# A change to a kernel

A Trainium2 kernel in raw Bass. Each change is traced through the code before it is run; then its result is given, and at the end why.

## The inputs

From the reference program:

~~~python
D_MODEL = 2048
BATCH = 1
SEQ = 256
DEPTH = 1
DEC_BATCH = 8
DEC_SEQ = 4
PAST_LEN = 1024
PAGE_SIZE = 128
GLA_HEADS = 4
GLA_DK = D_MODEL // 16
GLA_DV = D_MODEL // 8
GLA_GATE_RANK = 16
GLA_TAU = 16.0
GLA_CHUNK = 32
FOX_HEADS = 8
FOX_DH = D_MODEL // 16
Q_BLOCK = 128
N_GROUPS = 4
EXPERTS_PER_GROUP = 4
N_EXPERTS = N_GROUPS * EXPERTS_PER_GROUP
TOP_K_IN_GROUP = 2
D_EXPERT = D_MODEL // 4
RMS_EPS = 1e-6
GLA_KW = GLA_HEADS * GLA_DK
GLA_VW = GLA_HEADS * GLA_DV
FOX_W = FOX_HEADS * FOX_DH
IN_SPLIT = (GLA_KW, GLA_KW, GLA_VW, GLA_VW, GLA_GATE_RANK, FOX_W, FOX_W, FOX_W, FOX_HEADS, D_MODEL, D_MODEL)
D_IN = sum(IN_SPLIT)
kernel_name = 'hybrid_gla_fox_hmoe_step'
~~~

The reference program's inputs, by name, type and shape:

~~~text
x_prompt: float32 [1, 256, 2048]
x_sample: float32 [8, 4, 2048]
cache_k: float32 [1, 80, 128, 8, 128]
cache_v: float32 [1, 80, 128, 8, 128]
cache_logf: float32 [1, 80, 128, 8]
state_gla: float32 [1, 8, 4, 128, 256]
page_table: int32 [8, 8]
c_prompt: float32 [1, 2048]
c_sample: float32 [8, 2048]
w_ada: float32 [1, 2048, 12288]
b_ada: float32 [1, 12288]
g_norm1: float32 [1, 2048]
g_norm2: float32 [1, 2048]
g_final: float32 [2048]
w_in: float32 [1, 2048, 10264]
w_a2: float32 [1, 16, 512]
b_a: float32 [1, 512]
b_f: float32 [1, 8]
g_gla_norm: float32 [1, 256]
w_up_a: float32 [1, 1024, 2048]
w_up_b: float32 [1, 1024, 2048]
w_out: float32 [1, 2048, 2048]
w_grp: float32 [1, 2048, 4]
b_grp: float32 [1, 4]
w_exp: float32 [1, 2048, 16]
b_exp: float32 [1, 16]
w_gate_e: float32 [1, 16, 2048, 512]
w_up_e: float32 [1, 16, 2048, 512]
w_down_e: float32 [1, 16, 512, 2048]
~~~

## The kernel

This version passes the check below. Parts that the changes do not touch are left out, as marked.

~~~python
from contextlib import ExitStack
import concourse.bass as bass
from concourse import mybir
ALU = mybir.AluOpType
ACT = mybir.ActivationFunctionType
AX = mybir.AxisListType
F32 = mybir.dt.float32
I32 = mybir.dt.int32
P = 128
D = 2048
KT = D // P
TP = 256
DB, DT = 8, 4
TS = DB * DT
T = TP + TS
NC = 1 + DB
H_A, DV = 4, 256
VB = DV // P
H_B = 8
PAST, PAGE = 1024, 128
NPG = PAST // PAGE
NG, EG = 4, 4
NE = NG * EG
FE = D // 4
TT = 96
NT = T // TT
W = 64
NWIN = NE + (2 * T - NE) // W + 2
NROW = 2 * T + W
EPS = 1e-6
SCALE = float(P) ** -0.5
BIG = 1e30
N_SMALL = 10
SLOTS = 6
SLOT = 4096
COL_QB = 2 * 512 + 2 * 1024 + 16
COL_LRA = COL_QB - 16
COL_FB = COL_QB + 3 * 1024
COL_GA = COL_FB + 8
COL_GB = COL_GA + D
LEVELS = (64, 32, 16, 8, 4, 2, 1)
STEPS = {
# ... lines 43 to 56 left out
def ds(i, n):
    return bass.ds(i, n)
def build(nc, io, out):
    with ExitStack() as ctx:
        made = {}
        def sem(name):
            if name not in made:
                made[name] = ctx.enter_context(nc.semaphore(name))
            return made[name]
        reached = {name: 0 for name in STEPS}
        def step(name):
            for engine, names in STEPS.items():
                if name in names:
                    return sem(engine), names.index(name) + 1
        def reach(name):
            s, n = step(name)
            engine = [e for e, names in STEPS.items() if name in names][0]
            assert n == reached[engine] + 1, name
            reached[engine] = n
            return s
        def sb(name, shape, dt=F32):
            return ctx.enter_context(nc.sbuf_tensor(name, shape, dt))
# ... lines 79 to 101 left out
        h_rows = nc.dram_tensor("h_rows", [T, D], F32).ap()
        x_kept = nc.dram_tensor("x_kept", [P, KT * T], F32).ap()
        gates_kept = nc.dram_tensor("gates_kept", [P, 2 * KT * T], F32).ap()
        entries = nc.dram_tensor("entries", [W * NWIN, 4], F32).ap()
        r_rows = nc.dram_tensor("r_rows", [DB * H_B * NPG, PAGE], F32).ap()
        y_rows = nc.dram_tensor("y_rows", [2 * NROW, D // 2], F32).ap()
        ps = ctx.enter_context(nc.psum_tensor("ps", [P, 8, 512], F32))
        def slot(s):
            return ring[:, (s % SLOTS) * SLOT:(s % SLOTS + 1) * SLOT]
        def ztile(i, n=1):
            return z[:, i * T:(i + n) * T].rearrange("p (n t) -> p n t", t=T)
        qa, ka, va, ra = ztile(0, 4), ztile(4, 4), ztile(8, 8), ztile(16, 8)
        qb, kb, vb = ztile(24, 8), ztile(32, 8), ztile(40, 8)
# ... lines 115 to 122 left out
        xflat = xT[:, :, :].rearrange("p k t -> p (k t)")
# ... lines 124 to 129 left out
        wk = ring[:, 4 * SLOT:6 * SLOT]
# ... lines 131 to 135 left out
        def level_pair(n):
            return buf3[2 * (n % 2)], buf3[2 * (n % 2) + 1]
# ... lines 138 to 152 left out
        def state_of(b):
            first, _, o = states[(0, 0, 0, 0, 1, 1, 2, 2)[b]]
            return o[:, (b - first) * 1024:(b - first + 1) * 1024].rearrange("p (h v) -> p h v", h=H_A)
# ... lines 156 to 159 left out
        w3 = z[:, 8 * T:24 * T]
# ... lines 161 to 164 left out
        st_p = w3[:, 3640:3640 + 16]
        kbS = work2[0:TS, 0:1024]
        vbS = work2[0:TS, 1024:2048]
        ktR = wk[:, 0:8 * 512].rearrange("p (n t) -> p n t", n=8)
        pS = wk[:, 4096:4096 + 2 * 1056].rearrange("p (g n) -> p g n", g=2)
        r_rep = z[:, 32 * T:32 * T + 2 * PAST].rearrange("p (g n) -> p g n", g=2)
        pE = z[:, 32 * T + 2 * PAST:32 * T + 2 * PAST + 2 * 1056].rearrange("p (g n) -> p g n", g=2)
        pTS = w3[:, 1280:3328].rearrange("p (g n t) -> p g n t", g=2, n=8)
        pTN = w3[0:TS, 3328:3584].rearrange("p (g t) -> p g t", g=2)
        o_all = w3[:, 4300:4556].rearrange("p (g t) -> p g t", g=2)
# ... lines 175 to 180 left out
        after = rstd[:, 0:P]
        st_s = w3[:, 200:232]
        hflat = hT[:, :, :].rearrange("p k t -> p (k t)")
        def sig(g):
            return hflat[:, g % 2 * 8 * T:(g % 2 + 1) * 8 * T]
# ... lines 186 to 188 left out
        before = z[0:TT, 13600:13600 + TT]
# ... lines 190 to 217 left out
        ADA, WIN, UP, WOUT = 2, 18, 42, 50
        MOE = WOUT + 8
        EXTRA = DB
        LATER = 8
        def place(n):
            later = LATER if n >= UP and n % SLOTS < 2 else 0
            return n // SLOTS - (1 if n % SLOTS < 2 else 0) + later
        def freed(n):
            return place(n) + 1 + (EXTRA if n >= UP and n % SLOTS < 4 else 0)
        def freed_for_pages(s):
            return place(UP + s) + 1
        def filled(n):
            return 16 * (place(n) + 1)
        def used(n, turn):
            return sem(f"ring_free{n % SLOTS}"), turn + (freed(n) + 1)
        def later_place(m):
            return place(UP + m % 2) - LATER + m // 2
        def key_bank(n):
            return 5 if n == 15 else 4 + n % 3
        def key_bank_copied(n):
            before_n = [m for m in range(n - 16, n) if key_bank(m % 16) == key_bank(n)][-1]
            return before_n % 2, 8 + before_n // 2 + 1
        block = ctx.enter_context(nc.Block())
        @block.sync
        def _(sp):
            sp.dma_start(c_in[0:1, :], io["c_prompt"]).then_inc(sem("c_loaded"), 16)
            sp.dma_start(c_in[1:NC, :], io["c_sample"]).then_inc(sem("c_loaded"), 16)
            def load(dst, src):
                sp.dma_start(dst, src).then_inc(sem("small_loaded"), 16)
# ... lines 247 to 273 left out
            def store_gate(j):
                sp.wait_ge(sem("gate_copied"), j + 1)
                sp.dma_start(gates_kept[:, j * T:(j + 1) * T], stage[j % 3]).then_inc(sem(f"gate_kept{j % 3}"), 16)
# ... lines 277 to 286 left out
            def gates_back(g):
                for part in range(2):
                    sp.dma_start(sig(g)[:, part * 4 * T:(part + 1) * 4 * T],
                                 gates_kept[:, (part * KT + 4 * g) * T:(part * KT + 4 * g + 4) * T]).then_inc(sem(f"gates_back{g % 2}"), 16)
            def pages(b, s):
                name = ("cache_k", "cache_v")[s // 2]
                for n in range(4):
                    pg = sp.value_load(ptab[0:1, ds(b * NPG + (s % 2 * 4 + n), 1)], min_val=0, max_val=io["cache_k"].shape[1] - 1)
                    if n == 0:
                        if s == 2:
                            sp.wait_ge(*step("gla_scratch_free"))
                        sp.wait_ge(sem(f"ring_free{s}"), b + freed_for_pages(s))
                    sp.dma_start(slot(s)[:, n * 1024:(n + 1) * 1024],
                                 io[name][0, ds(pg, 1)].rearrange("a p h d -> (a p) (h d)")).then_inc(sem(f"kv_full{s}"), 16)
            pages(0, 0)
            pages(0, 1)
# ... lines 303 to 305 left out
            gates_back(1)
            with sp.Fori(0, DB - 1) as b:
                pages(b + 1, 0)
                pages(b, 2)
                pages(b, 3)
                pages(b + 1, 1)
            pages(DB - 1, 2)
            pages(DB - 1, 3)
            for n in range(8):
                if n == 4:
                    sp.wait_ge(*step("work_free"))
                if n == 6:
                    sp.wait_ge(sem("merged"), 1 + 4)
                    gates_back(2)
                sp.wait_ge(sem(f"ring_free{(UP + n) % SLOTS}"), freed(UP + n))
                src = io[("w_up_a", "w_up_b")[n % 2]][0, :, n // 2 * 512:(n // 2 + 1) * 512]
                sp.dma_start(slot(UP + n).rearrange("p (k n) -> p k n", k=8),
                             src.rearrange("(k p) n -> p k n", p=P)).then_inc(sem(f"ring_full{(UP + n) % SLOTS}"), 16)
            sp.wait_ge(sem("merged"), 1 + 8)
            gates_back(3)
            for n in range(8):
                j, q = n // 2, n % 2
                sp.wait_ge(sem(f"ring_free{(WOUT + n) % SLOTS}"), freed(WOUT + n))
                src = io["w_out"][0, q * 8 * P:(q + 1) * 8 * P, j * 512:(j + 1) * 512]
                sp.dma_start(slot(WOUT + n).rearrange("p (k n) -> p k n", k=8),
                             src.rearrange("(k p) n -> p k n", p=P)).then_inc(sem(f"ring_full{(WOUT + n) % SLOTS}"), 16)
            def expert(e, turn):
                for n in range(6):
                    s = (MOE + n) % SLOTS
                    sp.wait_ge(sem(f"ring_free{s}"), turn + freed(MOE + n))
                    if n < 4:
                        src = io[("w_gate_e", "w_up_e")[n % 2]][0, ds(e, 1)].rearrange("a (p k) n -> p (a k n)", p=P)[:, n // 2 * SLOT:(n // 2 + 1) * SLOT]
                    else:
                        src = io["w_down_e"][0, ds(e, 1)].rearrange("a (p k) n -> p (a k n)", p=P)[:, (n - 4) * SLOT:(n - 3) * SLOT]
                    sp.dma_start(slot(s), src).then_inc(sem(f"ring_full{s}"), 16)
# ... lines 341 to 366 left out
        def _(pool):
# ... lines 368 to 399 left out
            pool.dma_start(x_kept, xflat).then_inc(sem("x_kept"), 16)
# ... lines 401 to 403 left out
            pool.wait_ge(sem("x_kept"), 16)
# ... lines 405 to 441 left out
            for first, n, o in states:
                pool.dma_start(out["gla_sample"][0, first:first + n].rearrange("b h k v -> k b h v"),
                               o.rearrange("p (b h v) -> p b h v", b=n, h=H_A)).then_inc(sem("state_stored"), 16)
            pool.wait_ge(*step("ra_sig"))
            pool.tensor_tensor(sig8, ra, sig8, ALU.mult).then_inc(sem("gate_a_ready"), 1)
# ... lines 447 to 459 left out
            pool.tensor_tensor(oaT, oaT, sig8, ALU.mult)
            pool.drain()
            pool.sem_inc(sem("oa_final"), 1)
            pool.wait_ge(sem("state_stored"), 48)
            pool.dma_start(xflat, x_kept).then_inc(sem("x_back"), 16)
            pool.wait_ge(*step("s_new_copied"))
            r_heads = r_rows.rearrange("(m n) k -> m (n k)", n=NPG)
            for g in range(2):
                for j in range(DT):
                    pool.dma_start(r_rep[j:P:DT, g, :], r_heads[32 * g:32 * g + 32, :]).then_inc(sem(f"r_rep_full{g}"), 16)
            pool.wait_ge(*step("ob_ready"))
            pool.iota(iota_pos[:, :], pattern=[[1, T]], base=0, channel_multiplier=0, allow_small_or_imprecise_dtypes=True)
            pool.affine_select(out=before, in_=ones[0:TT, 0:TT], compare_op=ALU.is_gt, fill=0.0, base=0,
                               pattern=[[1, TT]], channel_multiplier=-1)
            for s in range(4):
# ... lines 475 to 488 left out
            for c in range(NT):
                for s in range(2):
                    pool.indirect_dma_start(entries, bass.IndirectOffsetOnAxis(ap=pos_i[:, 2 * c + s:2 * c + s + 1], axis=0),
                                            entry[:, c, s, :], None).then_inc(sem("entries_put"), 16)
            def gather(w):
                pool.tensor_copy(take, listed_i[0:W, ds(2 * w, 1)])
                pool.drain()
                pool.indirect_dma_start(hg, None, h_rows, bass.IndirectOffsetOnAxis(ap=take, axis=0)).then_inc(sem("hg_full"), 16)
# ... lines 497 to 513 left out
            pool.wait_ge(sem("state_stored"), 48)
            pool.wait_ge(sem("kv_stored"), 6 * 16)
        @block.tensor
        def _(pe):
            def mm(o, lhsT, rhs, start, stop, free=False):
                return nc.tensor.matmul(o, lhsT, rhs, start=start, stop=stop, skip_group_check=free)
            def release(name, count, *slots):
                pe.wait_ge(sem(name), count)
                for s in slots:
                    pe.sem_inc(sem(f"ring_free{s % SLOTS}"), 1)
            def tr(o, i):
                n = i.shape[0]
                return nc.tensor.transpose(o, i, ident[0:n, 0:n])
# ... lines 527 to 548 left out
            def turn(section, row, bank):
                pe.wait_ge(sem("mod_row_ready"), section + 1)
                for jt in range(4):
                    last = tr(ps[:, bank, jt * P:(jt + 1) * P], mod_row[:, row, jt * P:(jt + 1) * P])
                last.then_inc(sem("mod_turned"), 1)
# ... lines 554 to 760 left out
            for i in range(H_B + 1):
# ... lines 762 to 775 left out
                if i >= 1:
# ... lines 777 to 792 left out
                    last.then_inc(sem("fox_pv"), 1)
            pe.wait_ge(sem("fox_out"), H_B)
            for g in range(2):
                for c in range(4):
# ... lines 797 to 800 left out
            last.then_inc(reach("s_new_ready"), 1)
            pe.wait_ge(*step("s_new_copied"))
            pe.wait_ge(sem("gate_copied"), 32)
            def turn_keys(b, r):
                g, half = r % 2, r // 2
                if g == 0:
                    pe.wait_ge(sem(f"kv_full{half}"), b * 64 + 64)
                for c in range(4):
                    n = 4 * r + c
                    e, count = key_bank_copied(n)
                    pe.wait_ge(sem(f"kt_copied{e}"), b * 8 + count)
                    w = slot(half)
                    for pgi in range(4):
                        last = tr(ps[:, key_bank(n), pgi * PAGE:(pgi + 1) * PAGE],
                                  w[:, pgi * 1024 + (4 * g + c) * P:pgi * 1024 + (4 * g + c + 1) * P])
                    last.then_inc(sem("kt_turned_s"), 1)
                if g == 1:
                    release("kt_turned_s", b * 16 + 4 * (r + 1), half)
            def score(b, r):
                g, half = r % 2, r // 2
                pe.wait_ge(sem("kt_copied0"), b * 8 + (8 + 2 * (r + 1)))
                pe.wait_ge(sem("kt_copied1"), b * 8 + (8 + 2 * (r + 1)))
                for c in range(4):
                    last = mm(ps[32 * c:32 * c + 32, 2 * g + half, :], qb[:, 4 * g + c, TP:T], ktR[:, 4 * (r % 2) + c, :], True, True)
                last.then_inc(sem("s_scored"), 1)
            def sample_sequence(b, more):
                score(b, 0)
                turn_keys(b, 2)
                score(b, 1)
                turn_keys(b, 3)
                score(b, 2)
                score(b, 3)
                if more:
                    turn_keys(b + 1, 0)
                    turn_keys(b + 1, 1)
                pe.wait_ge(sem("o_all_ready"), b + 1)
                for g in range(2):
                    pe.wait_ge(sem("s_prob"), b * 2 + (g + 1))
                    for q in range(2):
                        for n in range(4):
                            last = tr(ps[:, 2 * g + q, n * P:(n + 1) * P], pE[:, g, (4 * q + n) * P:(4 * q + n + 1) * P])
                        last.then_inc(sem("pt_turned"), 1)
                pe.wait_ge(sem("kt_copied0"), b * 8 + (20 if more else 15))
                for g in range(2):
                    last = tr(ps[0:TS, 4, g * P:(g + 1) * P], pE[:, g, PAST:PAST + TS])
                last.then_inc(sem("pt_turned"), 1)
                for s in (2, 3):
                    pe.wait_ge(sem(f"kv_full{s}"), b * 64 + 64)
                for g in range(2):
                    pe.wait_ge(sem("pt_copied0"), b * 3 + (1 + 2 * g))
                    pe.wait_ge(sem("pt_copied1"), b * 2 + (g + 1))
                    for n in range(NPG):
                        for c in range(4):
                            h = 4 * g + c
                            v = slot(2 + n // 4)[:, (n % 4) * 1024 + h * P:(n % 4) * 1024 + (h + 1) * P]
                            mm(ps[32 * c:32 * c + 32, 7, g * P:(g + 1) * P], pTS[:, g, n, 32 * c:32 * c + 32], v, n == 0, False)
                    if g == 0:
                        pe.wait_ge(sem("pt_copied0"), b * 3 + 3)
                        pe.sem_inc(sem("pt_seen"), 1)
                    for c in range(4):
                        h = 4 * g + c
                        last = mm(ps[32 * c:32 * c + 32, 7, g * P:(g + 1) * P], pTN[:, g, 32 * c:32 * c + 32],
                                  vbS[:, h * P:(h + 1) * P], False, True)
                last.then_inc(sem("o_b_ready"), 1)
                release("o_b_ready", b + 1, 2, 3)
            turn_keys(0, 0)
            turn_keys(0, 1)
            with pe.Fori(0, DB - 1) as b:
                sample_sequence(b, True)
            sample_sequence(DB - 1, False)
            pe.wait_ge(sem("o_all_ready"), DB + 1)
            for g in range(2):
                last = tr(ps[:, 0, g * P:(g + 1) * P], o_all[:, g, :])
# ... lines 874 to 876 left out
            for n in range(32):
# ... lines 878 to 886 left out
                if t == 3:
                    release("up_tile", n + 1, at)
            pe.wait_ge(sem("merged"), 17)
            for n in range(KT):
                j, t = n // 4, n % 4
# ... lines 892 to 962 left out
            def turn_rows():
                for k in range(KT):
                    last = tr(ps[:, 1 + k // 8, (k % 8) * W:(k % 8 + 1) * W], hg.rearrange("t (p k) -> t k p", k=KT)[:, k, :])
                last.then_inc(sem("hs_turned"), 1)
# ... lines 967 to 1005 left out
        def _(act):
            def f(o, i, func, **kw):
                return nc.scalar.activation(o, i, func, **kw)
# ... lines 1009 to 1024 left out
            def win_round(i):
                for n in range(1, 12, 2):
                    act.wait_ge(sem("win_tile"), i * 12 + (n + 1))
                    f(z[:, ds(i * (12 * T) + n * T, T)], ps[:, n % 6, 0:T], ACT.Copy).then_inc(sem("win_bank_free1"), 1)
                    if n == 11:
                        act.wait_ge(sem("mod_summed"), i + 3)
                        act.wait_ge(sem("mod_turned"), i + 2)
                        f(mod_row[:, 2, :], ps[:, 7, :], ACT.Copy).then_inc(sem("mod_row_ready"), 1)
# ... lines 1033 to 1036 left out
            def keep_gates(*tiles):
                for j in tiles:
                    act.wait_ge(sem("gate_tile"), j + 1)
                    if j >= 3:
                        act.wait_ge(sem(f"gate_kept{j % 3}"), 16 * (j // 3))
                    f(stage[j % 3], ps[:, 7 - j % 2, 0:T], ACT.Copy).then_inc(sem("gate_copied"), 1)
# ... lines 1043 to 1083 left out
                             accum_out=st_p[:, 8 + 4 * (h % 2) + q:8 + 4 * (h % 2) + q + 1])
                last.then_inc(sem("fox_exp"), 1)
                keep_gates(*((), (26,), (27,), (), (28,), (29,), (30,), (31,))[h])
            def copy_keys(b, used, *batches):
                for n in batches:
                    act.wait_ge(sem("kt_turned_s"), b * 16 + (n + 1))
                    if used is not None:
                        act.wait_ge(sem("s_scored"), used)
                    f(ktR[:, 4 * (n // 4 % 2) + n % 4, :], ps[:, key_bank(n), :], ACT.Copy).then_inc(sem("kt_copied1"), 1)
            def sample_sequence(b, more):
                copy_keys(b, b * 4 + 1, 9, 11)
                copy_keys(b, b * 4 + 2, 13, 15)
                for g in range(2):
                    act.wait_ge(sem("s_max"), b * 2 + (g + 1))
                    f(pE[:, g, :], pS[:, g, :], ACT.Exp, scale=-1.0, bias=st_s[:, 4 * g:4 * g + 1],
                      accum_out=st_s[:, 24 + g:25 + g]).then_inc(sem("s_prob"), 1)
                    if more and g == 0:
                        copy_keys(b + 1, b * 4 + 3, 1)
                if more:
                    copy_keys(b + 1, b * 4 + 3, 3)
                    copy_keys(b + 1, b * 4 + 4, 5, 7)
                for g in range(2):
                    act.wait_ge(sem("pt_turned"), b * 5 + (2 * g + 2))
                    f(pTS[:, g, 4:8, :], ps[:, 2 * g + 1, :].rearrange("p (n t) -> p n t", n=4), ACT.Copy).then_inc(sem("pt_copied1"), 1)
            act.wait_ge(sem("oa_final"), 1)
            copy_keys(0, None, 1, 3, 5, 7)
            with act.Fori(0, DB - 1) as b:
                sample_sequence(b, True)
            sample_sequence(DB - 1, False)
            for g in range(4):
                act.wait_ge(sem(f"gates_back{g % 2}"), 32 * (g // 2 + 1))
                f(sig(g), sig(g), ACT.Sigmoid).then_inc(sem("gate_sig"), 1)
            act.wait_ge(sem("merged"), 17)
            act.dma_start(wrt[:, :, 0:4], io["w_grp"][0].rearrange("(k p) n -> p k n", p=P)).then_inc(sem("router_loaded"), 16)
            act.dma_start(wrt[:, :, 4:20], io["w_exp"][0].rearrange("(k p) n -> p k n", p=P)).then_inc(sem("router_loaded"), 16)
# ... lines 1119 to 1123 left out
            for k in range(KT):
                act.wait_ge(sem("h2_scaled"), k + 1)
                f(hT[:, k, 0:TP], hT[:, k, 0:TP], ACT.Identity, bias=modT[:, 48 + k, 0:1]).then_inc(sem("h2_shifted"), 1)
            for n in range(12):
                act.wait_ge(sem("htok_turned"), n + 1)
                f(hTok[:, n // 4, (n % 4) * 512:(n % 4 + 1) * 512], ps[0:TT, 2 + n % 4, :], ACT.Copy).then_inc(sem("htok_copied"), 1)
            act.wait_ge(sem("rt_shifted"), 1)
            f(rt[:, 400:412], rt[:, 400:412], ACT.Exp).then_inc(sem("rt_exp"), 1)
            act.wait_ge(sem("rt_shifted"), 2)
            f(rt[:, 420:423], rt[:, 420:423], ACT.Exp).then_inc(sem("rt_exp"), 1)
# ... lines 1134 to 1141 left out
            def copy_rows(n):
                act.wait_ge(sem("hs_turned"), n)
                for a in range(2):
                    last = f(hs[:, 8 * a:8 * a + 8, :], ps[:, 1 + a, :].rearrange("p (k t) -> p k t", t=W), ACT.Copy)
                last.then_inc(sem("hs_ready"), 1)
# ... lines 1147 to 1155 left out
            for c in range(3):
                n = P if c < 2 else TS
                act.wait_ge(sem("x3_ready"), c + 1)
                f(y_b[0:n, c, :], y_a[0:n, c, :], ACT.Square, accum_out=tok_ss[0:n, c:c + 1]).then_inc(sem("x3_squared"), 1)
                act.wait_ge(sem("x3_squared"), c + 1)
                f(tok_rs[0:n, c:c + 1], tok_ss[0:n, c:c + 1], ACT.Sqrt, scale=1.0 / D, bias=eps_col[0:n]).then_inc(sem("x3_root"), 1)
        @block.vector
        def _(v):
            def tt(o, a, b, op):
                return nc.vector.tensor_tensor(o, a, b, op)
            def tsc(o, a, s1, s2, op0, op1=None):
                return nc.vector.tensor_scalar(o, a, s1, s2, op0) if op1 is None else nc.vector.tensor_scalar(o, a, s1, s2, op0, op1)
            def stt(o, a, s, b, op0, op1):
                return nc.vector.scalar_tensor_tensor(out=o, in0=a, scalar=s, in1=b, op0=op0, op1=op1)
            def copy(o, a):
                return nc.vector.tensor_copy(o, a)
            for name, n in (("late_free0", 1), ("late_free1", 1), ("win_bank_free0", 3), ("win_bank_free1", 3),
                            ("up_bank_free", 8), ("gate_up_read", 1),
                            ("merged", 1), ("o_all_ready", 1), ("kt_copied0", 8), ("kt_copied1", 8),
                            *((f"ring_free{s}", 1) for s in range(SLOTS)),
                            ("y_bank_free", 1), ("y_out_free", 1)):
                v.sem_inc(sem(name), n)
# ... lines 1178 to 1193 left out
            def add_bias(section, bank):
                v.wait_ge(sem("mod_turned"), section + 1)
                at = section * KT
                at = slice(at, at + KT) if isinstance(section, int) else ds(at, KT)
                o = modT[:, at, :].rearrange("p (c t) n -> p t c n", c=4)
                s = ps[:, bank, :].rearrange("p (t c n) -> p t c n", t=4, c=4)[:, :, :, 0:NC]
                bias = vcol[:, at].rearrange("p (c t) -> p t c", c=4).unsqueeze(3).to_broadcast([P, 4, 4, NC])
                tt(o, s, bias, ALU.add).then_inc(sem("mod_ready"), 1)
# ... lines 1202 to 1220 left out
            def win_round(i):
                for n in range(0, 12, 2):
                    v.wait_ge(sem("win_tile"), i * 12 + (n + 1))
                    copy(z[:, ds(i * (12 * T) + n * T, T)], ps[:, n % 6, 0:T]).then_inc(sem("win_bank_free0"), 1)
                add_bias(i + 2, 6)
# ... lines 1226 to 1315 left out
            def halves(n):
                b = LEVELS[n]
                tm = T if b <= 2 else TP
                ql, kl = level_pair(n)
                return [a[:, :, 0:tm].rearrange("p h (n two t) -> p h n two t", two=2, t=b) for a in (cum, ql, kl, qa, ka)]
            def exponents(n):
                b = LEVELS[n]
                cv, qv, kv, _, _ = halves(n)
                if n >= 2:
                    v.wait_ge(sem("level_scored"), n - 1)
                for h in range(H_A):
                    ref = cv[:, h, :, 0, b - 1:b].to_broadcast([P, (T if b <= 2 else TP) // (2 * b), b])
                    tt(qv[:, h, :, 1, :], cv[:, h, :, 1, :], ref, ALU.subtract)
                    last = tt(kv[:, h, :, 0, :], ref, cv[:, h, :, 0, :], ALU.subtract)
                last.then_inc(sem("level_rel"), 1)
# ... lines 1331 to 1367 left out
            v.sem_inc(reach("kt_copied"), 1)
# ... lines 1369 to 1386 left out
            def mask_keys(b):
                tsc(kms[b % 2], ktS, own_seq[0:TS, b:b + 1], None, ALU.mult).then_inc(sem("km_ready"), 1)
# ... lines 1389 to 1425 left out
            v.wait_ge(sem("state_stored"), 48)
# ... lines 1427 to 1484 left out
            nc.vector.tensor_reduce(st_s[:, 16:18], pS[:, :, PAST:PAST + TS], AX.X, ALU.min)
            v.drain()
            v.sem_inc(reach("s_new_copied"), 1)
            def copy_keys(b, used, *batches):
                for n in batches:
                    v.wait_ge(sem("kt_turned_s"), b * 16 + (n + 1))
                    if used is not None:
                        v.wait_ge(sem("s_scored"), used)
                    copy(ktR[:, 4 * (n // 4 % 2) + n % 4, :], ps[:, key_bank(n), :]).then_inc(sem("kt_copied0"), 1)
            def sample_sequence(b, more):
                copy_keys(b, b * 4 + 1, 8, 10)
                copy_keys(b, b * 4 + 2, 12, 14)
                for g in range(2):
                    v.wait_ge(sem("s_scored"), b * 4 + (3 + g))
                    v.wait_ge(sem(f"r_rep_full{g}"), 64)
                    v.sem_inc(sem("score_seen"), 1)
                    nc.vector.tensor_tensor_reduce(pS[:, g, 0:PAST].rearrange("p (a n) -> p a n", a=2), ps[:, 2 * g:2 * g + 2, :],
                                                   r_rep[:, g, :].rearrange("p (a n) -> p a n", a=2), 1.0, st_s[:, 16 + g:17 + g],
                                                   ALU.add, ALU.min, st_s[:, 4 * g:4 * g + 1])
                    v.drain()
                    v.sem_inc(sem("s_max"), 1)
                if more:
                    copy_keys(b + 1, b * 4 + 3, 0, 2)
                    copy_keys(b + 1, b * 4 + 4, 4, 6)
                for g in range(2):
                    v.wait_ge(sem("pt_turned"), b * 5 + (2 * g + 1))
                    copy(pTS[:, g, 0:4, :], ps[:, 2 * g, :].rearrange("p (n t) -> p n t", n=4)).then_inc(sem("pt_copied0"), 1)
                v.wait_ge(sem("pt_turned"), b * 5 + 5)
                copy(pTN, ps[0:TS, 4, 0:2 * P].rearrange("p (g t) -> p g t", g=2)).then_inc(sem("pt_copied0"), 1)
                nc.vector.reciprocal(st_s[:, 26:28], st_s[:, 24:26])
                v.drain()
                tsc(st_s[:, 26:28], st_s[:, 26:28], own_seq[:, ds(b, 1)], None, ALU.mult)
                v.drain()
                v.wait_ge(sem("o_b_ready"), b + 1)
                for g in range(2):
                    last = stt(o_all[:, g, :], ps[:, 7, g * P:(g + 1) * P], st_s[:, 26 + g:27 + g], o_all[:, g, :], ALU.mult, ALU.add)
                v.drain()
                v.sem_inc(sem("o_all_ready"), 1)
            copy_keys(0, None, 0, 2, 4, 6)
            with v.Fori(0, DB - 1) as b:
                sample_sequence(b, True)
            sample_sequence(DB - 1, False)
            v.wait_ge(*step("o_all_turned"))
            copy(obT[:, :, TP:T].rearrange("p (g c) t -> p g c t", g=2), ps[:, 0, 0:2 * P].rearrange("p (g c t) -> p g c t", g=2, c=4))
            v.drain()
            v.sem_inc(reach("ob_ready"), 1)
            v.sem_inc(reach("work_free"), 1)
            for n in range(32):
# ... lines 1533 to 1539 left out
                if kind:
                    tt(mgT[:, 4 * g + t, :], mine[:, t, :], mine[:, 4 + t, :], ALU.add).then_inc(sem("merged"), 1)
            v.wait_ge(sem("x_back"), 16)
            def gated_add(k, bank, gate):
                stt(xT[:, k, 0:TP], ps[:, bank, 0:TP], modT[:, gate + k, 0:1], xT[:, k, 0:TP], ALU.mult, ALU.add)
                tt(shifted[:, :].rearrange("p (b t) -> p b t", t=DT), ps[:, bank, TP:T].rearrange("p (b t) -> p b t", t=DT),
                   modT[:, gate + k, 1:NC].unsqueeze(2).to_broadcast([P, DB, DT]), ALU.mult)
                v.drain()
                tt(xT[:, k, TP:T], xT[:, k, TP:T], shifted[:, :], ALU.add)
                v.drain()
# ... lines 1550 to 1572 left out
            def spread(a):
                return a.unsqueeze(2).to_broadcast([TT, NT, 4])
            def red(o, i, op):
                return nc.vector.tensor_reduce(o, i, AX.X, op)
            def first_max(o, i, m):
                red(m, i, ALU.max)
                v.drain()
                tt(o, i, spread(m), ALU.is_equal)
                v.drain()
                tt(o, o, ramp[0:TT, :].unsqueeze(1).to_broadcast([TT, NT, 4]), ALU.mult)
                v.drain()
                red(mx, o, ALU.max)
                v.drain()
                tt(o, ramp[0:TT, :].unsqueeze(1).to_broadcast([TT, NT, 4]), spread(mx), ALU.is_equal)
                v.drain()
            def outer(o, group, inner):
                return tt(o, group.unsqueeze(3).to_broadcast([TT, NT, NG, EG]), inner.unsqueeze(2).to_broadcast([TT, NT, NG, EG]), ALU.mult)
# ... lines 1590 to 1693 left out
            def finish(c):
                n = P if c < 2 else TS
                v.wait_ge(sem("x3_root"), c + 1)
                nc.vector.reciprocal(tok_rs[0:n, c:c + 1], tok_rs[0:n, c:c + 1])
                v.drain()
                stt(y_a[0:n, c, :], y_a[0:n, c, :], tok_rs[0:n, c:c + 1], gf_row[0:n, :], ALU.mult, ALU.mult).then_inc(sem("out_ready"), 1)
# ... lines 1700 to 1710 left out
_INS = ["x_prompt", "x_sample", "cache_k", "cache_v", "cache_logf", "state_gla", "page_table", "c_prompt", "c_sample",
        "w_ada", "b_ada", "g_norm1", "g_norm2", "g_final", "w_in", "w_a2", "b_a", "b_f", "g_gla_norm", "w_up_a",
        "w_up_b", "w_out", "w_grp", "b_grp", "w_exp", "b_exp", "w_gate_e", "w_up_e", "w_down_e"]
_OUTS = [("y_prompt", (1, TP, D)), ("y_sample", (DB, DT, D)), ("k_prompt", (1, 1, TP, H_B, P)), ("v_prompt", (1, 1, TP, H_B, P)),
         ("logf_prompt", (1, 1, TP, H_B)), ("gla_prompt", (1, 1, H_A, P, DV)), ("k_sample", (1, DB, DT, H_B, P)),
         ("v_sample", (1, DB, DT, H_B, P)), ("logf_sample", (1, DB, DT, H_B)), ("gla_sample", (1, DB, H_A, P, DV))]
def kernel(**inputs):
# ... lines 1718 to 1723 left out
    for name in _INS:
        a = _np.ascontiguousarray(inputs[name])
        arrays[f"in_{name}_dram"] = a
        io[name] = nc.dram_tensor(f"in_{name}_dram", a.shape, _mybir.dt.from_np(a.dtype), kind="ExternalInput").ap()
    for name, shape in _OUTS:
        out[name] = nc.dram_tensor(f"out_{name}_dram", shape, _mybir.dt.float32, kind="ExternalOutput").ap()
# ... lines 1730 to 1733 left out
~~~

## The check

Each version is built for the chip and then run in the instruction-level simulator with its race detector on. The run must end, and the outputs must be finite and agree with the reference within bounds. A version can fail by a data race, a semaphore race, a deadlock, NaN or inf, wrong values, a read of memory that it has not written, or a refusal by the build. The simulator fills memory that was never written with NaN and refuses most reads of bytes that still belong to an earlier tile.

## Change 1, to the kernel above

~~~diff
--- before.py
+++ after.py
@@ -165,9 +165,11 @@
         st_p = w3[:, 3640:3640 + 16]
         kbS = work2[0:TS, 0:1024]
         vbS = work2[0:TS, 1024:2048]
-        ktR = wk[:, 0:8 * 512].rearrange("p (n t) -> p n t", n=8)
-        pS = wk[:, 4096:4096 + 2 * 1056].rearrange("p (g n) -> p g n", g=2)
+        kT = wk.rearrange("p (r n e) -> p r n e", r=4, n=4)
+        q4 = w3[:, 240:240 + 1024].rearrange("p (h b t) -> p h b t", h=H_B, b=4)
+        pS = xflat[:, 0:2 * 1056].rearrange("p (g n) -> p g n", g=2)
         r_rep = z[:, 32 * T:32 * T + 2 * PAST].rearrange("p (g n) -> p g n", g=2)
+        r_turn = xflat[:, 2112:2112 + 2 * PAST].rearrange("p (g n) -> p g n", g=2)
         pE = z[:, 32 * T + 2 * PAST:32 * T + 2 * PAST + 2 * 1056].rearrange("p (g n) -> p g n", g=2)
         pTS = w3[:, 1280:3328].rearrange("p (g n t) -> p g n t", g=2, n=8)
         pTN = w3[0:TS, 3328:3584].rearrange("p (g t) -> p g t", g=2)
@@ -232,11 +234,6 @@
             return sem(f"ring_free{n % SLOTS}"), turn + (freed(n) + 1)
         def later_place(m):
             return place(UP + m % 2) - LATER + m // 2
-        def key_bank(n):
-            return 5 if n == 15 else 4 + n % 3
-        def key_bank_copied(n):
-            before_n = [m for m in range(n - 16, n) if key_bank(m % 16) == key_bank(n)][-1]
-            return before_n % 2, 8 + before_n // 2 + 1
         block = ctx.enter_context(nc.Block())
         @block.sync
         def _(sp):
@@ -306,9 +303,9 @@
             gates_back(1)
             with sp.Fori(0, DB - 1) as b:
                 pages(b + 1, 0)
+                pages(b + 1, 1)
                 pages(b, 2)
                 pages(b, 3)
-                pages(b + 1, 1)
             pages(DB - 1, 2)
             pages(DB - 1, 3)
             for n in range(8):
@@ -460,14 +457,13 @@
             pool.tensor_tensor(oaT, oaT, sig8, ALU.mult)
             pool.drain()
             pool.sem_inc(sem("oa_final"), 1)
-            pool.wait_ge(sem("state_stored"), 48)
-            pool.dma_start(xflat, x_kept).then_inc(sem("x_back"), 16)
             pool.wait_ge(*step("s_new_copied"))
             r_heads = r_rows.rearrange("(m n) k -> m (n k)", n=NPG)
             for g in range(2):
                 for j in range(DT):
                     pool.dma_start(r_rep[j:P:DT, g, :], r_heads[32 * g:32 * g + 32, :]).then_inc(sem(f"r_rep_full{g}"), 16)
             pool.wait_ge(*step("ob_ready"))
+            pool.dma_start(xflat, x_kept).then_inc(sem("x_back"), 16)
             pool.iota(iota_pos[:, :], pattern=[[1, T]], base=0, channel_multiplier=0, allow_small_or_imprecise_dtypes=True)
             pool.affine_select(out=before, in_=ones[0:TT, 0:TT], compare_op=ALU.is_gt, fill=0.0, base=0,
                                pattern=[[1, TT]], channel_multiplier=-1)
@@ -801,73 +797,58 @@
             last.then_inc(reach("s_new_ready"), 1)
             pe.wait_ge(*step("s_new_copied"))
             pe.wait_ge(sem("gate_copied"), 32)
-            def turn_keys(b, r):
-                g, half = r % 2, r // 2
-                if g == 0:
-                    pe.wait_ge(sem(f"kv_full{half}"), b * 64 + 64)
-                for c in range(4):
-                    n = 4 * r + c
-                    e, count = key_bank_copied(n)
-                    pe.wait_ge(sem(f"kt_copied{e}"), b * 8 + count)
-                    w = slot(half)
-                    for pgi in range(4):
-                        last = tr(ps[:, key_bank(n), pgi * PAGE:(pgi + 1) * PAGE],
-                                  w[:, pgi * 1024 + (4 * g + c) * P:pgi * 1024 + (4 * g + c + 1) * P])
-                    last.then_inc(sem("kt_turned_s"), 1)
-                if g == 1:
-                    release("kt_turned_s", b * 16 + 4 * (r + 1), half)
-            def score(b, r):
-                g, half = r % 2, r // 2
-                pe.wait_ge(sem("kt_copied0"), b * 8 + (8 + 2 * (r + 1)))
-                pe.wait_ge(sem("kt_copied1"), b * 8 + (8 + 2 * (r + 1)))
-                for c in range(4):
-                    last = mm(ps[32 * c:32 * c + 32, 2 * g + half, :], qb[:, 4 * g + c, TP:T], ktR[:, 4 * (r % 2) + c, :], True, True)
-                last.then_inc(sem("s_scored"), 1)
-            def sample_sequence(b, more):
-                score(b, 0)
-                turn_keys(b, 2)
-                score(b, 1)
-                turn_keys(b, 3)
-                score(b, 2)
-                score(b, 3)
-                if more:
-                    turn_keys(b + 1, 0)
-                    turn_keys(b + 1, 1)
-                pe.wait_ge(sem("o_all_ready"), b + 1)
+            def score(b):
+                pe.wait_ge(sem("pt_copied0"), b * 3)
+                pe.wait_ge(sem("pt_copied1"), b * 2)
+                for r in range(4):
+                    half, g = r // 2, r % 2
+                    pe.wait_ge(sem("keys_turned"), b * 4 + (r + 1))
+                    pe.sem_inc(sem("keys_seen"), 1)
+                    for part in range(4):
+                        for a in range(4):
+                            for c in range(4):
+                                rows = slice(32 * a, 32 * a + 32)
+                                k0 = c * P + 32 * part
+                                last = mm(ps[32 * c:32 * c + 32, a, (2 * g + half) * P:(2 * g + half + 1) * P], q4[rows, 4 * g + c, part, :],
+                                          kT[rows, r, :, k0:k0 + 32], part == 0, part == 3)
+                    last.then_inc(sem("s_scored"), 1)
+            def turn_probs(b):
                 for g in range(2):
-                    pe.wait_ge(sem("s_prob"), b * 2 + (g + 1))
+                    pe.wait_ge(sem("s_prob"), b * 4 + (2 * g + 2))
                     for q in range(2):
                         for n in range(4):
                             last = tr(ps[:, 2 * g + q, n * P:(n + 1) * P], pE[:, g, (4 * q + n) * P:(4 * q + n + 1) * P])
                         last.then_inc(sem("pt_turned"), 1)
-                pe.wait_ge(sem("kt_copied0"), b * 8 + (20 if more else 15))
                 for g in range(2):
                     last = tr(ps[0:TS, 4, g * P:(g + 1) * P], pE[:, g, PAST:PAST + TS])
                 last.then_inc(sem("pt_turned"), 1)
-                for s in (2, 3):
-                    pe.wait_ge(sem(f"kv_full{s}"), b * 64 + 64)
+            def weigh_values(b):
+                pe.wait_ge(sem("o_all_ready"), b + 1)
+                pe.wait_ge(sem("pt_copied0"), b * 3 + 3)
+                pe.wait_ge(sem("pt_copied1"), b * 2 + 2)
+                for half in range(2):
+                    pe.wait_ge(sem(f"kv_full{2 + half}"), b * 64 + 64)
+                    for g in range(2):
+                        for n in range(4 * half, 4 * half + 4):
+                            for c in range(4):
+                                h = 4 * g + c
+                                v = slot(2 + half)[:, (n % 4) * 1024 + h * P:(n % 4) * 1024 + (h + 1) * P]
+                                last = mm(ps[32 * c:32 * c + 32, 6 + g, 0:P], pTS[:, g, n, 32 * c:32 * c + 32], v, n == 0, False)
+                    last.then_inc(sem(f"ring_free{2 + half}"), 1)
                 for g in range(2):
-                    pe.wait_ge(sem("pt_copied0"), b * 3 + (1 + 2 * g))
-                    pe.wait_ge(sem("pt_copied1"), b * 2 + (g + 1))
-                    for n in range(NPG):
-                        for c in range(4):
-                            h = 4 * g + c
-                            v = slot(2 + n // 4)[:, (n % 4) * 1024 + h * P:(n % 4) * 1024 + (h + 1) * P]
-                            mm(ps[32 * c:32 * c + 32, 7, g * P:(g + 1) * P], pTS[:, g, n, 32 * c:32 * c + 32], v, n == 0, False)
-                    if g == 0:
-                        pe.wait_ge(sem("pt_copied0"), b * 3 + 3)
-                        pe.sem_inc(sem("pt_seen"), 1)
                     for c in range(4):
                         h = 4 * g + c
-                        last = mm(ps[32 * c:32 * c + 32, 7, g * P:(g + 1) * P], pTN[:, g, 32 * c:32 * c + 32],
+                        last = mm(ps[32 * c:32 * c + 32, 6 + g, 0:P], pTN[:, g, 32 * c:32 * c + 32],
                                   vbS[:, h * P:(h + 1) * P], False, True)
                 last.then_inc(sem("o_b_ready"), 1)
-                release("o_b_ready", b + 1, 2, 3)
-            turn_keys(0, 0)
-            turn_keys(0, 1)
+            pe.wait_ge(sem("q4_ready"), 1)
+            score(0)
+            turn_probs(0)
             with pe.Fori(0, DB - 1) as b:
-                sample_sequence(b, True)
-            sample_sequence(DB - 1, False)
+                score(b + 1)
+                weigh_values(b)
+                turn_probs(b + 1)
+            weigh_values(DB - 1)
             pe.wait_ge(sem("o_all_ready"), DB + 1)
             for g in range(2):
                 last = tr(ps[:, 0, g * P:(g + 1) * P], o_all[:, g, :])
@@ -1084,32 +1065,19 @@
                              accum_out=st_p[:, 8 + 4 * (h % 2) + q:8 + 4 * (h % 2) + q + 1])
                 last.then_inc(sem("fox_exp"), 1)
                 keep_gates(*((), (26,), (27,), (), (28,), (29,), (30,), (31,))[h])
-            def copy_keys(b, used, *batches):
-                for n in batches:
-                    act.wait_ge(sem("kt_turned_s"), b * 16 + (n + 1))
-                    if used is not None:
-                        act.wait_ge(sem("s_scored"), used)
-                    f(ktR[:, 4 * (n // 4 % 2) + n % 4, :], ps[:, key_bank(n), :], ACT.Copy).then_inc(sem("kt_copied1"), 1)
-            def sample_sequence(b, more):
-                copy_keys(b, b * 4 + 1, 9, 11)
-                copy_keys(b, b * 4 + 2, 13, 15)
+            def sample_sequence(b):
                 for g in range(2):
                     act.wait_ge(sem("s_max"), b * 2 + (g + 1))
-                    f(pE[:, g, :], pS[:, g, :], ACT.Exp, scale=-1.0, bias=st_s[:, 4 * g:4 * g + 1],
-                      accum_out=st_s[:, 24 + g:25 + g]).then_inc(sem("s_prob"), 1)
-                    if more and g == 0:
-                        copy_keys(b + 1, b * 4 + 3, 1)
-                if more:
-                    copy_keys(b + 1, b * 4 + 3, 3)
-                    copy_keys(b + 1, b * 4 + 4, 5, 7)
+                    f(pE[:, g, PAST:PAST + TS], pS[:, g, PAST:PAST + TS], ACT.Exp, scale=-1.0, bias=st_s[:, 4 * g:4 * g + 1],
+                      accum_out=st_s[:, 28 + g:29 + g]).then_inc(sem("s_prob"), 1)
+                    f(pE[:, g, 0:PAST].rearrange("p (n a i) -> p a n i", n=NPG, a=4), pS[:, g, 0:PAST].rearrange("p (a n i) -> p a n i", n=NPG, a=4),
+                      ACT.Exp, scale=-1.0, bias=st_s[:, 4 * g:4 * g + 1], accum_out=st_s[:, 24 + g:25 + g]).then_inc(sem("s_prob"), 1)
                 for g in range(2):
                     act.wait_ge(sem("pt_turned"), b * 5 + (2 * g + 2))
                     f(pTS[:, g, 4:8, :], ps[:, 2 * g + 1, :].rearrange("p (n t) -> p n t", n=4), ACT.Copy).then_inc(sem("pt_copied1"), 1)
             act.wait_ge(sem("oa_final"), 1)
-            copy_keys(0, None, 1, 3, 5, 7)
-            with act.Fori(0, DB - 1) as b:
-                sample_sequence(b, True)
-            sample_sequence(DB - 1, False)
+            with act.Fori(0, DB) as b:
+                sample_sequence(b)
             for g in range(4):
                 act.wait_ge(sem(f"gates_back{g % 2}"), 32 * (g // 2 + 1))
                 f(sig(g), sig(g), ACT.Sigmoid).then_inc(sem("gate_sig"), 1)
@@ -1171,7 +1139,7 @@
                 return nc.vector.tensor_copy(o, a)
             for name, n in (("late_free0", 1), ("late_free1", 1), ("win_bank_free0", 3), ("win_bank_free1", 3),
                             ("up_bank_free", 8), ("gate_up_read", 1),
-                            ("merged", 1), ("o_all_ready", 1), ("kt_copied0", 8), ("kt_copied1", 8),
+                            ("merged", 1), ("o_all_ready", 1),
                             *((f"ring_free{s}", 1) for s in range(SLOTS)),
                             ("y_bank_free", 1), ("y_out_free", 1)):
                 v.sem_inc(sem(name), n)
@@ -1485,45 +1453,61 @@
             nc.vector.tensor_reduce(st_s[:, 16:18], pS[:, :, PAST:PAST + TS], AX.X, ALU.min)
             v.drain()
             v.sem_inc(reach("s_new_copied"), 1)
-            def copy_keys(b, used, *batches):
-                for n in batches:
-                    v.wait_ge(sem("kt_turned_s"), b * 16 + (n + 1))
-                    if used is not None:
-                        v.wait_ge(sem("s_scored"), used)
-                    copy(ktR[:, 4 * (n // 4 % 2) + n % 4, :], ps[:, key_bank(n), :]).then_inc(sem("kt_copied0"), 1)
-            def sample_sequence(b, more):
-                copy_keys(b, b * 4 + 1, 8, 10)
-                copy_keys(b, b * 4 + 2, 12, 14)
+            for part in range(4):
+                for a in range(4):
+                    last = copy(q4[32 * a:32 * a + 32, :, part, :], qb[32 * part:32 * part + 32, :, TP:T])
+            last.then_inc(sem("q4_ready"), 1)
+            def turn_keys(b, again=True):
+                for r in range(4):
+                    half, g = r // 2, r % 2
+                    if g == 0:
+                        v.wait_ge(sem(f"kv_full{half}"), b * 64 + 64)
+                    if again:
+                        v.wait_ge(sem("s_scored"), b * 4 + (r - 3))
+                    nc.vector.transpose(kT[:, r], slot(half).rearrange("p (n g e) -> p n g e", n=4, g=2)[:, :, g]).then_inc(sem("keys_turned"), 1)
+                    if g == 1:
+                        v.wait_ge(sem("keys_turned"), b * 4 + (r + 1))
+                        v.sem_inc(sem(f"ring_free{half}"), 1)
+            def find_max(b):
+                v.wait_ge(sem("s_scored"), b * 4 + 4)
+                v.sem_inc(sem("score_seen"), 1)
                 for g in range(2):
-                    v.wait_ge(sem("s_scored"), b * 4 + (3 + g))
-                    v.wait_ge(sem(f"r_rep_full{g}"), 64)
-                    v.sem_inc(sem("score_seen"), 1)
-                    nc.vector.tensor_tensor_reduce(pS[:, g, 0:PAST].rearrange("p (a n) -> p a n", a=2), ps[:, 2 * g:2 * g + 2, :],
-                                                   r_rep[:, g, :].rearrange("p (a n) -> p a n", a=2), 1.0, st_s[:, 16 + g:17 + g],
+                    nc.vector.tensor_tensor_reduce(pS[:, g, 0:PAST].rearrange("p (a m) -> p a m", a=4), ps[:, 0:4, g * 256:(g + 1) * 256],
+                                                   r_turn[:, g, :].rearrange("p (a m) -> p a m", a=4), 1.0, st_s[:, 16 + g:17 + g],
                                                    ALU.add, ALU.min, st_s[:, 4 * g:4 * g + 1])
                     v.drain()
                     v.sem_inc(sem("s_max"), 1)
-                if more:
-                    copy_keys(b + 1, b * 4 + 3, 0, 2)
-                    copy_keys(b + 1, b * 4 + 4, 4, 6)
+            def copy_probs(b):
                 for g in range(2):
                     v.wait_ge(sem("pt_turned"), b * 5 + (2 * g + 1))
                     copy(pTS[:, g, 0:4, :], ps[:, 2 * g, :].rearrange("p (n t) -> p n t", n=4)).then_inc(sem("pt_copied0"), 1)
                 v.wait_ge(sem("pt_turned"), b * 5 + 5)
                 copy(pTN, ps[0:TS, 4, 0:2 * P].rearrange("p (g t) -> p g t", g=2)).then_inc(sem("pt_copied0"), 1)
-                nc.vector.reciprocal(st_s[:, 26:28], st_s[:, 24:26])
+                tt(st_s[:, 26:28], st_s[:, 24:26], st_s[:, 28:30], ALU.add)
+                v.drain()
+                nc.vector.reciprocal(st_s[:, 26:28], st_s[:, 26:28])
                 v.drain()
                 tsc(st_s[:, 26:28], st_s[:, 26:28], own_seq[:, ds(b, 1)], None, ALU.mult)
                 v.drain()
+            def add_out(b):
                 v.wait_ge(sem("o_b_ready"), b + 1)
                 for g in range(2):
-                    last = stt(o_all[:, g, :], ps[:, 7, g * P:(g + 1) * P], st_s[:, 26 + g:27 + g], o_all[:, g, :], ALU.mult, ALU.add)
+                    last = stt(o_all[:, g, :], ps[:, 6 + g, 0:P], st_s[:, 26 + g:27 + g], o_all[:, g, :], ALU.mult, ALU.add)
                 v.drain()
                 v.sem_inc(sem("o_all_ready"), 1)
-            copy_keys(0, None, 0, 2, 4, 6)
+            turn_keys(0, False)
+            for g in range(2):
+                v.wait_ge(sem(f"r_rep_full{g}"), 64)
+                copy(r_turn[:, g, :].rearrange("p (a n i) -> p a n i", a=4, n=NPG), r_rep[:, g, :].rearrange("p (n a i) -> p a n i", n=NPG, a=4))
+            v.drain()
+            find_max(0)
+            copy_probs(0)
             with v.Fori(0, DB - 1) as b:
-                sample_sequence(b, True)
-            sample_sequence(DB - 1, False)
+                turn_keys(b + 1)
+                find_max(b + 1)
+                add_out(b)
+                copy_probs(b + 1)
+            add_out(DB - 1)
             v.wait_ge(*step("o_all_turned"))
             copy(obT[:, :, TP:T].rearrange("p (g c) t -> p g c t", g=2), ps[:, 0, 0:2 * P].rearrange("p (g c t) -> p g c t", g=2, c=4))
             v.drain()
~~~

### Trace

1. Hunks, in order.
 - Layout: `ktR` gives way to `kT`, all of `wk` (slots 4 and 5, 8192 columns). `q4` is new at w3 240..1264. `pS` moves to xflat 0..2112, and `r_turn` is new at xflat 2112..4160.
 - Helpers `key_bank` and `key_bank_copied` go.
 - SP: `pages(b + 1, 1)` moves ahead of `pages(b, 2)`.
 - Pool: the `x_back` DMA moves behind `ob_ready`, and its `state_stored` wait goes.
 - PE: `score` uses 32-row tiles into banks 0-3; `turn_probs` uses banks 0-4; `weigh_values` uses banks 6 and 7.
 - ACT: `s_prob` now gets four increments a sequence; the key copies go.
 - DVE: the `kt_copied0/1` seeds go; `q4` copies, `turn_keys`, `find_max`, `copy_probs` and `add_out` come in.

2. Layout sizes. xflat is 16*288 = 4608 columns, and `r_turn` ends at 4160. `kT` is 4*4*512 = 8192, which fills `wk`. `q4` is 8*4*32 = 1024 and ends at 1264, below `pTS` at 1280; `st_s` ends at 232. Other w3 names on the omitted lines cannot be tested. `st_s[:, 28:30]` lies within its 32 columns.

3. Is the old content of xflat finished with before `pS` is written there? Pool waits `sem("x_kept"), 16` before it stores the states, and DVE runs `v.wait_ge(sem("state_stored"), 48)` ahead of the code around `s_new_copied`. The exact line that fills `pS[:, :, PAST:]` is omitted. The removed Pool wait on `state_stored` is thus also held by DVE, whose `ob_ready` now precedes the DMA. At `ob_ready` every exp has been consumed, since `copy_probs(7)` waits on `pt_turned`. `gated_add` still comes after `x_back`.

4. Key turning. `nc.vector.transpose` over [128, 4, 512] is taken as 32x32 blocks, as the Trainium skill's VectorE page describes that transpose. Then kT[32a+i, r, n, c*128+32*part+k] holds token 32a+k, dimension 32*part+i. `q4[rows, 4*g+c, part, :]` holds dimensions 32*part+i in each row group a. The sum over four parts gives the full 128-long dot product. Output columns are (2g+half)*128 + n*32 + k in bank a, token n*128+32a+k. `r_turn` is ordered (a n i) to match, and the exp puts it back in (n a i) order. The values agree.

5. Does the 32-row tiling break a PSUM rule? Row tile a writes bank a only, so two row tiles never share a bank. Column tiles c sit in separate quadrants. For one bank and quadrant, part 0 starts and parts 1-3 accumulate before the next r starts, so no open group loses its bits. `weigh_values` keeps the two g groups open together, but in banks 6 and 7; that is sound too.

6. Ring counts. Slots 0 and 1 get one DVE increment per sequence after its wait on `keys_turned`; slots 2 and 3 get one from the last matmul of each half. One per sequence, as with the former `release`. kT reuse: `turn_keys(b+1)` for r waits `s_scored` at 4(b+1)+r-3 = 4b+r+1, exactly the score of the same r in sequence b. For b+1 = 1, r = 0 that is 1; for b+1 = 7, r = 3 it is 28.

7. Deadlock? Sequence 0: DVE turns, PE scores, DVE finds the maximum, ACT exps, PE turns, both copy. Loop trip b: `turn_keys(b+1)` needs pages (b+1, 0) and (b+1, 1), which SP now issues before pages (b, 2). `weigh_values(b)` waits `o_all_ready` at b+1, met by the seed 1 plus b calls of `add_out`. `add_out(b)` then has its `o_b_ready`. The last trip, b = 6, and the trailing calls close likewise. No cycle.

8. PSUM banks 0-3 between `find_max` and `turn_probs`. Scores of both g now share every bank: `find_max` reads `ps[:, 0:4, g * 256:(g + 1) * 256]`, so g = 1 reads columns 256..511 of banks 0, 1, 2 and 3. PE then writes `ps[:, 2 * g + q, n * P:(n + 1) * P]`: for g = 0 that is all 512 columns of banks 0 and 1. What must come first? `pe.wait_ge(sem("s_prob"), b * 4 + (2 * g + 2))`, for sequence 0 and g = 0 the value 2.

9. ACT reaches 2 after both exps of g = 0, and these wait only on `s_max` at b*2+1 = 1. DVE increments `s_max` to 1 after its g = 0 reduce and then begins the g = 1 reduce. So at `s_prob` = 2 the g = 1 read of banks 0 and 1 may still be running. The third increment is the first that implies `s_max` = 2, and PE does not ask for it until g = 1.

10. Does some other line order the pair? In sequence 0, `score(0)` is followed directly by `turn_probs(0)`. In trip b = 3, `weigh_values(3)` stands between, with waits on `o_all_ready` at 4, `pt_copied0` at 12, `pt_copied1` at 8 and `kv_full`. All belong to sequence 3 or earlier; DVE makes `add_out(3)` only after `find_max(4)`. `score_seen` is incremented in `find_max` before the reads, and no printed line waits on it. The last trip is the same with `turn_probs(7)`. Nothing orders DVE's g = 1 read against PE's g = 0 write.

11. Consequence. The transposes overwrite g = 1 scores in columns 256..511 of banks 0 and 1, and TensorE writes a bank and quadrant that VectorE may be reading; the Trainium skill's PSUM page names such a pair a collision, whatever the columns. Before the change, g owned banks 2g and 2g+1, so the wait per g was enough; the new bank layout removed that separation.

12. Remaining reuse. `score(b+1)` waits `pt_copied0` 3(b+1) and `pt_copied1` 2(b+1), so banks 0-3 are free by then. Before exp of b+1 rewrites `pE`, `s_max` of b+1 implies DVE passed `pt_turned` 5b+5. `st_s` 26..27 is used by `add_out(b)` before `copy_probs(b+1)` rewrites it. `r_turn` is drained before `find_max(0)`. These are closed.

13. Weighing. One fault stands: the PE write of banks 0 and 1 against the second `find_max` read, unordered on every sequence from the first. Wrong g = 1 scores would follow only on some timings, while the missing order is present on all of them. The race detector is expected to report it first.

Verdict before the run: it fails with a data race (chance of passing: 6 in 100).

### Result

The version failed with a data race.

~~~text
PsumBankConflict: PSUM bank conflict (core 0): PE WRITE(ps) and the earlier DVE READ(ps) both use PSUM bank 0, partitions 0-31, and nothing orders them: the earlier instruction is DVE instruction #458 and engine PE is only synchronized with DVE instructions through #457.
Prior Instruction I-6726 : DVE TENSOR_TENSOR_REDUCE_ADD_MIN out=[dt.float32@xT_set+1056:[[4608, 128], [1, 1024]], dt.float32@z_set+2508:[[13824, 128], [1, 1]]] in=[dt.float32@ps_set+256:[[4096, 128], [512, 4], [1, 256]], dt.float32@xT_set+3136:[[4608, 128], [1, 1024]], dt.float32@z_set+2521:[[13824, 128], [1, 1]], 1] isa_opcode=174 verify=True op_name=TENSOR_TENSOR_REDUCE_ADD_MIN rd1_en=True subdim=0 shape=CustomDveShape.TTSS imm2=0.0 row=1 perf_max=0 stateful=False 
Current Instruction I-3833 :  PE Matmult wait:S[s_prob]>=2 out=[dt.float32@ps_set:[[4096, 128], [1, 128]]] in=[dt.float32@ident_set:[[128, 128], [1, 128]], dt.float32@z_set+11264:[[13824, 128], [1, 128]]] start_tensor_calc=True stop_tensor_calc=True is_transpose=True tile_size=(128, 128) tile_position=(0, 0) 
~~~

## Trying a fix

Steps 8 to 11 found it. DVE #458, reading ps from column 256 over four banks, is the g = 1 reduce of `find_max`; PE I-3833 is a g = 0 transpose in `turn_probs`, held only by S[s_prob]>=2. The repair needs PE to require `s_max` = 2 first, which the third `s_prob` increment carries.

~~~diff
--- before.py
+++ after.py
@@ -815,5 +815,5 @@
             def turn_probs(b):
                 for g in range(2):
-                    pe.wait_ge(sem("s_prob"), b * 4 + (2 * g + 2))
+                    pe.wait_ge(sem("s_prob"), b * 4 + (g + 3))
                     for q in range(2):
                         for n in range(4):
~~~

For g = 0 the wait becomes 4b+3, whose last increment follows ACT's wait for both drained reduces; for g = 1 it stays 4b+4. All four `s_prob` increments come from ACT without needing PE's transposes, so no cycle arises. The remaining risk is a fault the first one hid: left-out names overlapping `q4` in `w3`, or a left-out use of `xflat`. The printed reuse of banks, `pE`, `pTS` and the ring slots appears ordered. Chance of passing: 80 in 100.

The patched version passed the check.

The run confirms that the third `s_prob` increment orders both reduces before the first transpose, and it shows no further fault in the simulator; the patched version was not run on a chip. The patch cures the fault. It gives up the overlap of g = 0 transposes with the g = 1 reduce, and also waits for ACT's small g = 1 exp, which a direct wait on `s_max` at `b * 2 + 2` would not need.

## Why change 1 failed

The deciding rule, from the Trainium skill's PSUM page, is that two engines must not touch one bank and quadrant at once. The page reports an error and wrong read data on trn2, and transposes into columns 256 to 511 also destroy unread scores, so a chip would be harmed when the timing overlaps. Before the change g owned banks `2 * g:2 * g + 2`, which protected these lines.

The trace in hindsight. The forecast was right. Steps 8 to 10 decided it: step 8 set the g = 1 read beside the g = 0 write, step 9 counted the increments, and step 10 found no other wait. Step 11 named what protected the old layout.

Step 3 rested partly on the left-out line that fills the new-key columns of `pS`, and step 2 left other `w3` names untested. The patched version keeps those lines and changes only one wait count, so its pass settles both doubts for the simulator. The same holds for the step 4 layout and the step 7 waits.

To carry over. When a change spreads two groups' results over the same PSUM banks and quadrants, recheck every wait that was counted per group: a later writer on another engine must wait for every group's read of the banks and quadrants that it writes, not only for the first group's.
